# A change to a kernel

A Trainium2 kernel in Tile. Each change is traced through the code before it is run; then its result is given, and at the end why.

## The inputs

From the reference program:

~~~python
D_MODEL = 1024
BATCH = 1
SEQ = 256
DEPTH = 4
N_MIXERS = 3
D_FF = 2816
EPS = 1e-6
GDN_HEADS = 8
GDN_DK = 128
GDN_DV = 128
GDN_CONV = 4
GDN_CHUNK = 64
SC_WIDTH = 3
NSA_HEADS = 16
NSA_KV_HEADS = 4
NSA_GROUP = NSA_HEADS // NSA_KV_HEADS
NSA_DH = 64
CMP_BLOCK = 32
CMP_STRIDE = 16
CMP_HIDDEN = 256
SLC_BLOCK = 64
SLC_TOPK = 16
N_LOCAL = 2
WINDOW = 512
NSA_Q_BLOCK = 32
ROPE_THETA = 10000.0
NEG = -1e30
FORCE = 1e9
N_GDN = (DEPTH + 2) // 3
N_SC = (DEPTH + 1) // 3
N_NSA = DEPTH // 3
kernel_name = "hybrid_gdn_shortconv_nsa_macaron"
~~~

The reference program's inputs, by name, type and shape:

~~~text
x: float32 [1, 256, 1024]
positions: int32 [1, 256]
ffn_norm: float32 [4, 2, 1024]
ffn_w_gate_up: float32 [4, 2, 1024, 5632]
ffn_w_down: float32 [4, 2, 2816, 1024]
mixer_norm: float32 [4, 1024]
gdn_w_in: float32 [2, 1024, 4112]
gdn_conv_w: float32 [2, 4, 3072]
gdn_A_log: float32 [2, 8]
gdn_dt_bias: float32 [2, 8]
gdn_out_norm: float32 [2, 128]
gdn_w_out: float32 [2, 1024, 1024]
sc_w_in: float32 [1, 1024, 3072]
sc_conv_w: float32 [1, 3, 1024]
sc_w_out: float32 [1, 1024, 1024]
nsa_w_in: float32 [1, 1024, 2608]
nsa_q_norm: float32 [1, 64]
nsa_k_norm: float32 [1, 3, 64]
nsa_cmp_pe: float32 [1, 2, 32, 64]
nsa_cmp_w1: float32 [1, 2, 2048, 256]
nsa_cmp_b1: float32 [1, 2, 256]
nsa_cmp_w2: float32 [1, 2, 256, 64]
nsa_cmp_b2: float32 [1, 2, 64]
nsa_w_out: float32 [1, 1024, 1024]
~~~

## The kernel

This version passes the check below. Parts that the changes do not touch are left out, as marked.

~~~python
from contextlib import ExitStack
import concourse.bass as bass
import concourse.tile as tile
from concourse import mybir
from concourse._compat import with_exitstack
F32 = mybir.dt.float32
F32R = mybir.dt.float32r
BF16 = mybir.dt.bfloat16
I32 = mybir.dt.int32
AF = mybir.ActivationFunctionType
OP = mybir.AluOpType
AX = mybir.AxisListType
D = 1024
S = 256
DFF = 2816
KT = D // 128
# ... lines 17 to 23 left out
class Weights:
    ROOM, LOADS = 6, 4
    def __init__(self, tc, ctx):
        self.nc = tc.nc
        self.raw_pool = ctx.enter_context(tc.tile_pool(name="raw", bufs=self.LOADS))
        self.part_pool = ctx.enter_context(tc.tile_pool(name="parts", bufs=self.ROOM))
        self.srcs, self.halves, self.last, self.kept = [], [], {}, set()
        self.raw, self.parts = {}, {}
        self.loaded = self.high = self.low = self.retired = self.freed = 0
    def add(self, srcs, halves):
        first, piece = len(self.srcs), len(self.halves) // 2
        self.srcs += srcs
        for n, view in halves:
            self.last[first + n] = len(self.halves)
            self.halves.append((first + n, view))
        return list(range(piece, len(self.halves) // 2))
    def keep(self, srcs):
        first = len(self.srcs)
        self.srcs += srcs
        self.kept.update(range(first, len(self.srcs)))
        return list(range(first, len(self.srcs)))
# ... lines 45 to 50 left out
    def free(self):
        while self.freed < self.loaded and self.freed not in self.kept and self.last[self.freed] < self.low:
# ... lines 53 to 61 left out
    def load(self):
        while self.loaded < min(self.freed + self.LOADS, len(self.srcs)):
            src = self.srcs[self.loaded]
            raw = self.view(self.raw_pool.tile([128, 2048], F32, name="raw"), src.shape[1:])
# ... lines 66 to 75 left out
    def hi(self):
# ... lines 77 to 79 left out
        raw = self.half(g)
        self.parts[g] = [self.view(self.part_pool.tile([128, 1024], F32R, name=x), raw.shape[1:])
                         for x in ("whi", "wlo")]
        self.nc.scalar.activation(self.parts[g][0], raw, AF.Copy)
# ... lines 84 to 91 left out
    def ahead(self, i):
        while self.high < min(2 * i + 2, len(self.halves), self.retired + self.ROOM):
# ... lines 94 to 98 left out
        while self.low < self.high:
# ... lines 100 to 110 left out
def kernel_body(ctx, tc, plan, a, out):
    nc = tc.nc
    ctx.enter_context(tc.manual_schedule())
    const = ctx.enter_context(tc.tile_pool(name="const", bufs=1))
    big = ctx.enter_context(tc.tile_pool(name="big", bufs=1))
    work = ctx.enter_context(tc.tile_pool(name="work", bufs=2))
    psum = ctx.enter_context(tc.tile_pool(name="psum", bufs=1, space=bass.MemoryType.PSUM))
    W = Weights(tc, ctx)
    def bank(tag="acc"):
        return psum.tile([128, 512], F32, name=tag, tag=tag, bufs=4)
    def mid():
        return bank("mid")
    def b8(dt, name, shape=(KT, S)):
        return big.tile([128, *shape], dt, name=name, tag="b8", bufs=10)
    def t2(name, shape=(2, S), dt=F32):
        return work.tile([128, *shape], dt, name=name, tag="t2", bufs=8)
# ... lines 127 to 138 left out
        return ids
    def add_cols(w, c0, n):
        w = w.rearrange("(k p) n -> p k n", p=128)
        ids = []
        for c in range(c0, c0 + n, 512):
            ids += W.add([w[:, h:h + 4, c:c + 512] for h in (0, 4)],
                         [(h, lambda r, s=s: r[:, :, s * 256:(s + 1) * 256]) for s in range(2) for h in range(2)])
        return ids
    def add_wide(w, c):
        w = w.rearrange("(k p) n -> p k n", p=128)
        return W.add([w[:, h:h + 4, c:c + 512] for h in (0, 4)],
                     [(h, lambda r, s=s: r[:, 2 * s:2 * s + 2]) for h in range(2) for s in range(2)])
    steps = []
    for kind, layer, i in plan:
        if kind == "ffn":
            steps.append((add_pairs(a["ffn_w_gate_up"][layer, i]), add_rows(a["ffn_w_down"][layer, i], DFF)))
        if kind == "gdn":
            w = a["gdn_w_in"][i]
            steps.append((add_pairs(w[:, :2 * D]), add_pairs(w[:, 2 * D:4 * D]), add_rows(a["gdn_w_out"][i], D)))
        if kind == "nsa":
# ... lines 159 to 165 stand in the diff
            steps.append((add_pairs(w[:, D:]), add_cols(w, 0, D), add_rows(a["sc_w_out"][i], D)))
    W.load()
    ij = const.tile([128, 128], I32, name="ij")
    nc.gpsimd.iota(ij, pattern=[[1, 128]], base=0, channel_multiplier=-1)
    ident = const.tile([128, 128], F32, name="ident")
    nc.vector.tensor_scalar(ident, ij, 0.0, None, op0=OP.is_equal)
    ones = const.tile([128, 128], F32, name="ones")
    nc.vector.memset(ones, 1.0)
    neghalf = const.tile([128, 16], F32, name="neghalf")
    nc.vector.memset(neghalf, -0.5)
    x = const.tile([128, KT, S], F32, name="x")
    xin = b8(F32, "xin", (2, D))
    nc.scalar.dma_start(xin, a["x"][0].rearrange("(t p) d -> p t d", p=128))
    norm_rows = t2("norm_rows", (128,))[:96]
    nc.scalar.dma_start(norm_rows[:64], a["ffn_norm"].rearrange("l i (k p) -> (l i k) p", p=128))
    nc.scalar.dma_start(norm_rows[64:], a["mixer_norm"].rearrange("l (k p) -> (l k) p", p=128))
    p = bank()
    nc.tensor.transpose(p[:, :96], norm_rows, ident[:96, :96])
    norms = const.tile([128, 96], F32, name="norms")
    nc.vector.tensor_copy(norms, p[:, :96])
    for k in range(0, KT, 2):
        p = bank().rearrange("p (k t) -> p k t", k=2)
        for kk in range(2):
            for t in range(2):
                nc.tensor.transpose(p[:, kk, t * 128:(t + 1) * 128],
                                    xin[:, t, (k + kk) * 128:(k + kk + 1) * 128], ident)
# ... lines 192 to 194 left out
    def norm_start():
        n = Normed()
        n.hi, n.lo = b8(F32R, "xhi"), b8(F32R, "xlo")
        n.sq = b8(F32, "sq")
        return n
    def norm_hi(n, k, col):
        for kk in (k, k + 1):
            nc.scalar.activation(n.hi[:, kk], x[:, kk], AF.Copy, scale=norms[:, col + kk:col + kk + 1])
# ... lines 203 to 210 left out
    def norm_sums(n):
# ... lines 212 to 214 left out
        n.r = work.tile([128, 2], F32, name="rcol")
        nc.vector.tensor_scalar(n.r, p[:, :2], 1.0 / D, EPS, op0=OP.mult, op1=OP.add)
        nc.gpsimd.tensor_tensor(n.r, n.r, neghalf[:, :2], op=OP.pow)
    def norm_rows(n):
        dg = t2("dg", (2, 128))
        for t in range(2):
            nc.vector.tensor_scalar(dg[:, t], ident, n.r[:, t:t + 1], None, op0=OP.mult)
# ... lines 222 to 224 left out
        n.rb = work.tile([128, S], F32, name="rb")
        nc.vector.tensor_copy(n.rb, p)
    def mm3(o, w, x, first, last):
        nc.tensor.matmul(o, w[0], x[0], start=first, stop=False, skip_group_check=True)
        nc.tensor.matmul(o, w[0], x[1], start=False, stop=False, skip_group_check=True)
        nc.tensor.matmul(o, w[1], x[0], start=False, stop=last, skip_group_check=True)
    def pair(tag="acc"):
        return bank(tag).rearrange("p (s t) -> p s t", s=2)
    def rest(steps):
        while True:
# ... lines 235 to 238 left out
    def add_rows_steps(pieces, inputs, ktiles, scale, next_col):
        outs = [pair("mid") for _ in range(4)]
        nn = None
        for q, j in enumerate(pieces):
            last = q == len(pieces) - 1
# ... lines 244 to 246 left out
            for kk, m in ([(kk, m) for m in range(0, KT, 2) for kk in range(2)] if last else
# ... lines 248 to 250 left out
                for s in range(2):
                    sl = slice((m + s) * 128, (m + s + 1) * 128)
                    mm3(outs[m // 2][:, s], (hi[:, sl], lo[:, sl]), inputs(k), k == 0 and s == 0, k == ktiles - 1)
                if last and kk == 1:
                    nc.vector.scalar_tensor_tensor(x[:, m:m + 2], outs[m // 2], scale, x[:, m:m + 2],
# ... lines 256 to 270 left out
    def two_cols(j, acc, ks, n):
        for k in ks:
# ... lines 273 to 275 left out
            for s in range(2):
                mm3(acc[:, s], (hi[:, s], lo[:, s]), (n.hi[:, k], n.lo[:, k]), k == 0 and s == 0, k == KT - 1)
    def dense(j, n, between=None):
        acc = pair()
        W.use(j)
        two_cols(j, acc, range(4), n)
        if between:
            between()
        two_cols(j, acc, range(4, KT), n)
        W.retire(j)
        return acc
    def two_first(pieces, n):
        accs = [dense(pieces[0], n), pair()]
        W.use(pieces[1])
        for k in range(KT):
# ... lines 291 to 294 left out
            if k == 4:
                norm_rows(n)
                W.ahead(pieces[0] + 3)
            two_cols(pieces[1], accs[1], [k], n)
        W.retire(pieces[1])
        W.ahead(pieces[1] + 3)
        return accs
    def ffn(pieces, n, next_col, loads):
        gu, dn = pieces
        hh, hl = [], []
        def tail(m, acc):
# ... lines 306 to 308 left out
            nc.vector.tensor_mul(t, acc[:, 0], n.rb)
# ... lines 310 to 315 left out
            nc.vector.tensor_mul(h, acc[:, 1], sr)
            if m % 8 == 0:
                hh.append(b8(F32R, "hhi"))
                hl.append(b8(F32R, "hlo"))
            hi, lo = hh[m // 8][:, m % 8], hl[m // 8][:, m % 8]
            nc.scalar.activation(hi, h, AF.Copy)
            W.lo()
            nc.vector.tensor_sub(lo, h, hi)
        accs = two_first(gu, n)
        for m in range(2):
            tail(m, accs[m])
        for m in range(2, FT):
            acc = dense(gu[m], n)
            tail(m, acc)
# ... lines 330 to 333 left out
    def sc_consts():
# ... lines 335 to 337 left out
        nc.tensor.transpose(p[:, :24], sc_rows, ident[:24, :24])
        nc.vector.tensor_copy(sc_taps, p[:, :24])
    def sc(pieces, n, next_col):
        cx, bs, outs = pieces
        sc_consts()
        y = b8(F32, "sc_y")
        zh, zl = b8(F32R, "sc_zh"), b8(F32R, "sc_zl")
        def tail(m, acc, rb2):
# ... lines 346 to 348 left out
            nc.vector.tensor_mul(t, acc[:, 0], rb2)
            nc.vector.tensor_mul(c, acc[:, 1], t)
            W.lo()
            yc = t2("t_y")[:, 0]
            nc.scalar.activation(yc, c, AF.Copy, scale=sc_taps[:, 16 + m:17 + m])
# ... lines 354 to 359 left out
        accs = two_first(cx, n)
        rb2 = work.tile([128, S], F32, name="rb2", bufs=1)
        nc.vector.tensor_mul(rb2, n.rb, n.rb)
        for m in range(2):
            tail(m, accs[m], rb2)
        for m in range(2, KT):
            tail(m, dense(cx[m], n), rb2)
        for m in range(0, KT, 2):
            acc = dense(bs[m // 2], n)
            W.hi()
            z = t2("t_z")
            nc.vector.tensor_mul(z, acc, y[:, m:m + 2])
            W.hi()
            nc.scalar.activation(zh[:, m:m + 2], z, AF.Copy)
# ... lines 374 to 376 left out
        return add_rows_out(outs, lambda k: (zh[:, k], zl[:, k]), KT, 1.0, next_col)
# ... lines 378 to 380 left out
    dram = ctx.enter_context(tc.tile_pool(name="dram", bufs=1, space=bass.MemoryType.DRAM))
    def small(name, shape, dt=F32):
        return work.tile([128, *shape], dt, name=name, bufs=1)
    def gdn_masks():
# ... lines 385 to 413 left out
        if not hasattr(G, "identb"):
            G.identb = const.tile([128, 128], BF16, name="identb")
            nc.vector.tensor_copy(G.identb, ident)
# ... lines 417 to 419 left out
    def gdn_loads(g, i):
# ... lines 421 to 428 left out
        on = small("onorm", (1,))
# ... lines 430 to 434 left out
        p = mid()
        nc.tensor.transpose(p[:, :96], rows, ident[:96, :96])
# ... lines 437 to 439 left out
        nc.scalar.activation(g.ab[0], wab, AF.Copy)
        nc.vector.tensor_sub(g.ab[1], wab, g.ab[0])
        g.on = small("onhalf", (1,))
        nc.vector.tensor_scalar(g.on, on, 0.5, None, op0=OP.mult)
    def gdn_decays(g, n):
        p = mid()[:16, :S]
# ... lines 446 to 448 left out
        nc.scalar.activation(c, p, AF.Copy)
        yield
        p = mid()[:, :32].rearrange("p (t c) -> p t c", t=2)
        for t in range(2):
            nc.tensor.transpose(p[:, t], c[:, t * 128:(t + 1) * 128], ident[:16, :16])
# ... lines 454 to 482 left out
        nc.gpsimd.tensor_mul(g.g, q, eA[:, None, :].to_broadcast([128, 2, 8]))
        yield
        p = mid()[:, :32].rearrange("p (x t h) -> p x t h", x=2, t=2)
# ... lines 486 to 500 left out
    def tiles(j, n, engine=None):
        acc = pair()
        W.use(j)
        for k in range(KT):
            if k:
                yield
            two_cols(j, acc, [k], n)
            converted(k, engine)
        W.retire(j)
        return [acc]
    class Dense:
        def __init__(self, work):
            self.tails, self.done = [], 0
            self.steps, self.finished = self.run(work), False
        def run(self, work):
            for products, tail in work:
                acc = yield from products
                self.tails.append(tail(acc))
# ... lines 519 to 522 left out
        def fill(self, steps):
            for _ in range(steps):
                next(self.steps, None)
                self.done += 1
                self.pump()
        def until(self, step):
            self.fill(max(0, step - self.done))
        def meet(self, condition):
            while not condition():
                self.fill(1)
            print("met", self.done)
        def products(self):
            for _ in self.steps:
                self.done += 1
                self.pump()
    def l2(name, shape=(2, S), dt=F32):
        return work.tile([128, *shape], dt, name=name, tag="l2", bufs=5)
# ... lines 540 to 542 left out
    def conv_silu(t, taps, tiles, o):
        for s, m in enumerate(tiles):
            nc.scalar.activation(o[:, s], t[:, s], AF.Copy, scale=taps[:, 72 + m:73 + m])
        yield from wait(2)
# ... lines 547 to 551 left out
        yield from wait(4)
        nc.scalar.activation(t, o, AF.Tanh, scale=0.5)
        yield from wait(2)
        nc.vector.scalar_tensor_tensor(o, t, 1.0, o, op0=OP.add, op1=OP.mult)
    def four(tag="mid"):
        return bank(tag).rearrange("p (x c) -> p x c", x=4)
    def gdn(pieces, n, next_col, g):
        qk, vg, outs = pieces
# ... lines 560 to 562 left out
        for half in range(2):
            h = Gdn()
            h.ready, h.values = False, 0
            h.ga = b8(F32, "ga", (4, 2, 2, 128))
            k = b8(F32, "gk", (4, 4, 128))
            h.kE, h.kd, h.qd, h.g0 = (k[:, q] for q in range(4))
            H.append(h)
        def scaled(acc):
            while not hasattr(n, "rb"):
                yield
            t = t2("g_t")
            nc.vector.tensor_mul(t, acc, n.rb[:, None, :].to_broadcast([128, 2, S]))
            yield
            return t
        def head_in(h, acc):
            t = yield from scaled(acc)
            o = l2("g_qk")
            yield from conv_silu(t, g.taps, (h, 8 + h), o)
            yield from wait(3)
            QK[h] = o
        def head_mid(h):
            x, f = QK[h], H[h // 4]
            e = h % 4
            pk = mid().rearrange("p (t s c) -> p t s c", t=2, s=2)
            for t in range(2):
                for s in range(2):
                    nc.tensor.transpose(pk[:, t, s], x[:, s, t * 128:(t + 1) * 128], ident)
            pg = mid()[:, :256].rearrange("p (t c) -> p t c", t=2)
            for t in range(2):
                nc.tensor.matmul(pg[:, t], g.g[:, t, h:h + 1].to_broadcast([128, 128]), G.tri,
                                 start=t == 0, stop=False, skip_group_check=True)
            pa = mid().rearrange("p (t s c) -> p t s c", t=2, s=2)
            for t in range(2):
                c = slice(t * 128, (t + 1) * 128)
# ... lines 597 to 603 left out
            nc.scalar.activation(f.kd[:, e], pk[:, 0, 1], AF.Copy, scale=g.ekd[:, h:h + 1])
            nc.scalar.activation(f.kE[:, e], pk[:, 1, 1], AF.Copy, scale=g.egc[:, h:h + 1])
            nc.gpsimd.tensor_mul(f.qd[:, e], x[:, 0, 128:], eb)
            yield
            nc.tensor.matmul(pg, G.identb, G.neg, start=False, stop=True, skip_group_check=True)
# ... lines 609 to 611 left out
            nc.vector.tensor_mul(f.ga[:, e], pa, dm[:, :, None, :].to_broadcast([128, 2, 2, 128]))
            yield
        def vg_in(m, acc):
            h, e = H[m // 4], m % 4
            t = yield from scaled(acc)
            th, o = t2("g_th", (S,)), t2("g_v", (1, S))
            nc.scalar.activation(th, t[:, 1], AF.Tanh, scale=0.5)
            nc.vector.scalar_tensor_tensor(h.gates[e // 2][:, e % 2], th, 1.0, t[:, 1], op0=OP.add, op1=OP.mult)
            yield from conv_silu(t[:, :1], g.taps, (16 + m,), o)
            yield from wait(3)
            p = bank()[:, :256].rearrange("p (t c) -> p t c", t=2)
            for t in range(2):
                nc.tensor.transpose(p[:, t], o[:, 0, t * 128:(t + 1) * 128], ident)
            yield
            for t in range(2):
                nc.scalar.activation(h.v[:, 2 * e + t], p[:, t], AF.Copy, scale=h.sv[:, 2 * e + t:2 * e + t + 1])
            h.values += 1
        def lanes(q):
            h = H[q]
            i = b8(F32, "gi", (2, 8, 128))
            h.iv, h.ivt = i[:, 0], i[:, 1]
            w = b8(F32, "gv", (16, 128))
            h.v, h.S, h.u0 = w[:, :8], w[:, 8:12], None
            h.gates = [h.g0.rearrange("p (s t) c -> p s (t c)", s=2),
# ... lines 636 to 645 left out
            nc.vector.tensor_mul(h.B, h.B, nD[:, :, None].to_broadcast([128, 8, 128]))
            db = dram.tile([4, 8, 32, 32], F32, name="db", bufs=2)
            di = dram.tile([4, 8, 32, 32], F32, name="di", bufs=2)
            for b in range(4):
                r = slice(32 * b, 32 * b + 32)
# ... lines 651 to 657 left out
            V, T = X[:, 0], X[:, 1].rearrange("p e c -> p (e c)")
            nc.gpsimd.tensor_copy(V, G.eye32)
            yield from wait(3)
# ... lines 661 to 664 left out
            yield from wait(6)
            M = M.rearrange("p x (y c) -> p (x y) c", c=32)
            for k in range(31):
                e, c = k // 4 + 1, 31 - k
                t = T[:, :e * c].rearrange("p (e c) -> p e c", c=c)
                nc.gpsimd.tensor_mul(t, M[:, k:k + 1, k + 1:].to_broadcast([128, e, c]),
                                     V[:, :e, k:k + 1].to_broadcast([128, e, c]))
# ... lines 672 to 676 left out
            yield from wait(4)
            for b in range(4):
                r = slice(32 * b, 32 * b + 32)
                nc.sync.dma_start(h.iv[r, :, r], di[b].rearrange("h e c -> e h c"))
            yield from wait(16 if q == 0 else 10)
            h.ready = True
        def merges(q, tag):
# ... lines 684 to 686 left out
            for x in range(2):
                p = four(tag)
                for y in range(4):
                    nc.tensor.transpose(p[:, y], iv[x][:, y], ident)
                nc.scalar.activation(ivt[x], p, AF.Copy)
            yield
            for mask, last in ((G.m1, False), (G.m2, True)):
                pt = []
                for x in range(2):
                    p = four(tag)
# ... lines 697 to 699 left out
                    nc.vector.tensor_mul(pt[x], p, mask[:, None, :].to_broadcast([128, 4, 128]))
                yield
                for x in range(2):
                    p = four(tag)
                    for y in range(4):
                        nc.tensor.matmul(p[:, y], pt[x][:, y], iv[x][:, y], start=True, stop=True)
                    if not last:
                        p2 = four(tag)
# ... lines 708 to 712 left out
        def scan(q, tag):
# ... lines 714 to 717 left out
            def every(f):
                p = four(tag)
# ... lines 720 to 723 left out
            nc.vector.tensor_mul(v[:, :, 0], p, D[:, :, 0, None].to_broadcast([128, 4, 128]))
            p = every(lambda e, o: nc.tensor.matmul(o, h.kE[:, e], iv[:, 2 * e + 1], start=True, stop=True))
            nc.scalar.activation(wT, p, AF.Copy, scale=-1.0)
            yield
            p = every(lambda e, o: nc.tensor.matmul(o, h.kd[:, e], v[:, e, 0], start=True, stop=True))
            nc.scalar.activation(h.S, p, AF.Copy)
# ... lines 730 to 735 left out
            nc.vector.tensor_mul(v[:, :, 1], p, D[:, :, 1, None].to_broadcast([128, 4, 128]))
# ... lines 737 to 743 left out
        def finish(q, t, tag):
# ... lines 745 to 753 left out
            for e in range(4):
                nc.scalar.activation(o[:, e], h.o[t][:, e], AF.Copy, scale=rf[:, e:e + 1])
            yield
            p = four(tag)
            for e in range(4):
                nc.tensor.transpose(p[:, e], o[:, e], ident)
            c = slice(t * 128, (t + 1) * 128)
            for m in range(2):
                og = o[:, 2 * m:2 * m + 2]
                nc.vector.scalar_tensor_tensor(og, p[:, 2 * m:2 * m + 2], g.on, h.gates[m][:, :, c],
                                               op0=OP.mult, op1=OP.mult)
            if not z:
                z.extend((b8(F32R, "gzh"), b8(F32R, "gzl")))
            zh, zl = (y[:, 4 * q:4 * q + 4, c] for y in z)
            nc.scalar.activation(zh, o, AF.Copy)
            nc.vector.tensor_sub(zl, o, zh)
            yield
        dense = Dense([(tiles(qk[h], n, nc.gpsimd if h > 1 else None), lambda acc, h=h: head_in(h, acc[0])) for h in range(8)]
                      + [(tiles(vg[m], n), lambda acc, m=m: vg_in(m, acc[0])) for m in range(8)])
        dense.fill(10)
        norm_sums(n)
        dense.fill(2)
# ... lines 776 to 778 left out
        dense.fill(2)
        for _, steps in zip(decays, (2, 11, 2)):
            dense.fill(steps)
        for h in range(8):
            dense.meet(lambda: h in QK)
            for _, steps in zip(head_mid(h), (3, 3)):
                dense.fill(steps)
            if h % 4 == 3:
                dense.tails.append(lanes(h // 4))
                dense.pump()
        def during(chain, steps):
            for _ in chain:
                dense.fill(steps)
        dense.meet(lambda: H[0].ready)
        during(merges(0, "mid"), 2)
        dense.meet(lambda: H[0].values == 4)
# ... lines 795 to 800 left out
        during(outputs(0, "mid"), 2)
        dense.products()
        rows = add_rows_steps(outs, lambda k: (z[0][:, k], z[1][:, k]), KT, 1.0, next_col)
# ... lines 804 to 808 left out
        while not (H[1].ready and H[1].values == 4):
            dense.pump()
            filled(1)
        for chain, steps in ((merges(1, "acc"), 1), (outputs(1, "acc"), 1)):
# ... lines 813 to 817 left out
    def nsa_loads(g, i):
# ... lines 819 to 836 left out
        nc.scalar.activation(g.wg[0], w, AF.Copy)
        nc.vector.tensor_sub(g.wg[1], w, g.wg[0])
        p = mid()
        nc.tensor.transpose(p[:, :32], rows[:32, 0], ident[:32, :32])
        nc.tensor.transpose(p[:, 32:36], rows[:4, 1], ident[:4, :4])
        g.pe = small("npe", (36,))
        nc.vector.tensor_copy(g.pe, p[:, :36])
        if not hasattr(G, "identb"):
            G.identb = const.tile([128, 128], BF16, name="identb")
            nc.vector.tensor_copy(G.identb, ident)
# ... lines 847 to 850 left out
        g.cneg = small("ncneg", (2, 16))
        nc.vector.tensor_scalar(g.cneg, im, 0.0, -1e30, op0=OP.is_lt, op1=OP.mult)
        g.any = small("nany", (2,))
        nc.vector.tensor_scalar(g.any, im[:, :, 0], 0.0, None, op0=OP.is_ge)
# ... lines 855 to 857 left out
        T = l2("nang", (8, 32 * 2))
# ... lines 859 to 861 left out
        ang, n, v, sn, cs = (T[:, q].rearrange("p (t f) -> p t f", t=2) for q in range(1, 6))
# ... lines 863 to 870 left out
        nc.vector.scalar_tensor_tensor(cs, v, -1.0, v, op0=OP.mult, op1=OP.max)
        nc.vector.tensor_scalar(cs, cs, -1.0, PI / 2, op0=OP.mult, op1=OP.add)
        nc.scalar.activation(sn, v, AF.Sin)
        nc.scalar.activation(cs, cs, AF.Sin)
        yield
        c = b8(F32, "nsa_c", (1792,))
        g.rope = c[:, :768].rearrange("p (q x t d) -> p q x t d", q=3, x=2, t=2)
        g.vc = c[:, 768:1792].rearrange("p (g x d) -> p g x d", g=4, x=4)
        for q, w in ((0, 0), (1, 2), (2, 3)):
            for h in range(2):
                own, other = (g.rows[:, w, None, 32 * x:32 * x + 32].to_broadcast([128, 2, 32]) for x in (h, 1 - h))
                f = slice(32 * h, 32 * h + 32)
                nc.vector.tensor_mul(g.rope[:, q, 0, :, f], cs, own)
                nc.vector.scalar_tensor_tensor(g.rope[:, q, 1, :, f], sn, 2.0 * h - 1.0, other,
                                               op0=OP.mult, op1=OP.mult)
        nc.vector.tensor_mul(g.rows[:, 1], g.rows[:, 1], g.rows[:, 0])
        nc.gpsimd.memset(g.vc, 0.0)
    def wide(js, n, engine=None):
        accs = [bank(), bank()]
        for q, j in enumerate(js):
            W.use(j)
            for kk in range(4):
                k = 4 * q + kk
                wh, wl = W.part(j, kk)
                for t in range(2):
                    if k or t:
                        yield
                    xh, xl = (v[:, k, t * 128:(t + 1) * 128] for v in (n.hi, n.lo))
                    nc.tensor.matmul(accs[t], xh, wh, start=k == 0, stop=False)
                    nc.tensor.matmul(accs[t], xh, wl, start=False, stop=False)
                    nc.tensor.matmul(accs[t], xl, wh, start=False, stop=k == KT - 1)
                    converted(2 * kk + t, engine)
# ... lines 903 to 909 stand in the diff
        def gate_products():
            p = bank()[:48, :S]
            for k in range(KT):
                if k:
                    yield
                mm3(p, [v[:, k] for v in g.wg], (n.hi[:, k], n.lo[:, k]), k == 0, k == KT - 1)
            return p
        def gates_in(acc):
            c = t2("gate_rows", (S,))[:48]
            nc.scalar.activation(c, acc, AF.Copy)
            rh = small("nrh", (2,))
            nc.vector.tensor_scalar(rh, n.r, 0.5, None, op0=OP.mult)
            yield from wait(2)
            p = mid()[:, :96].rearrange("p (t c) -> p t c", t=2)
            for t in range(2):
                nc.tensor.transpose(p[:, t], c[:, t * 128:(t + 1) * 128], ident[:48, :48])
            yield
            for t in range(2):
                nc.scalar.activation(gates[:, t], p[:, t].rearrange("p (h x) -> p h x", x=3), AF.Tanh,
# ... lines 929 to 934 stand in the diff
            while not hasattr(n, "rb"):
                yield
            ev = t2("ev")
            nc.vector.tensor_mul(ev, acc, n.rb[:, None, :].to_broadcast([128, 2, S]))
            yield from wait(2)
            nc.gpsimd.dma_start(kv2[:64, s, 1::2], ev[64:])
            nc.gpsimd.dma_start(kv2[64:, s, 0::2, :S - 1], ev[:64, :, 1:])
            nc.scalar.activation(kv2[:64, s, 0::2], ev[:64], AF.Copy)
            nc.scalar.activation(kv2[64:, s, 1::2, :S - 1], ev[64:, :, 1:], AF.Copy)
            yield from wait(8 if s == 0 else 10)
            while s and "blk" not in ready:
                yield
            for h in range(2):
                src = kv2[:, s, :, 16 * h:16 * h + 240].rearrange("p g (c m l) -> p g c m l", c=15, l=2)[..., 0]
                pe = g.pe[:, None, 16 * s + 8 * h:16 * s + 8 * h + 8].to_broadcast([128, 15, 8])
                for q in range(4):
                    nc.vector.tensor_add(blk[h][:, :, q].rearrange("p m c -> p c m"), src[:, q], pe)
                yield
            ready.add(("blk", s))
        def compress(s, ws):
            while ("blk", s) not in ready:
                yield
            ph = mid()[:, :128].rearrange("p (x c) -> p x c", x=2)
# ... lines 958 to 966 stand in the diff
                W.release(ws[h])
            ready.add("blk")
            return ph
        hk = small("nhk", (2, 60))
        kc2 = small("nkc2", (4, 2, 16))
        def compressed(s, ph):
            z = t2("cz", (4, 2, 60))
            v, u, w = z[:, 0], z[:, 1], z[:, 2]
            for x in range(2):
                nc.vector.tensor_scalar(v[:, x], ph[:, x, :60], g.pe[:, 32 + 2 * s + x:33 + 2 * s + x], None, op0=OP.add)
            nc.vector.tensor_mul(u, v, v)
            nc.vector.tensor_scalar(u, u, 0.044715, 1.0, op0=OP.mult, op1=OP.add)
            nc.vector.tensor_mul(u, u, v)
            yield
            nc.scalar.activation(w, u, AF.Tanh, scale=GELU)
            yield from wait(2)
            if s == 0:
                nc.vector.scalar_tensor_tensor(hk, w, 1.0, v, op0=OP.add, op1=OP.mult)
                yield from wait(2)
                p = mid()
# ... lines 987 to 997 left out
                yield from wait(2)
                nc.vector.scalar_tensor_tensor(kc[:, 1], kc[:, 0], ms, g.rows[:60, 1], op0=OP.mult, op1=OP.mult)
                nc.vector.tensor_copy(kc[:, 0], kc[:, 1])
                nc.vector.memset(kc2, 0.0)
                yield from wait(2)
                p = mid()
                nc.tensor.transpose(p[:, :60], kc, ident[:60, :60])
                yield
                for x in range(2):
                    r = slice(64 * x, 64 * x + 64)
                    nc.vector.tensor_copy(kc2[r, :, x, :15], p[r, :60].rearrange("p (g c) -> p g c", c=15))
            else:
                nc.vector.scalar_tensor_tensor(w, w, 1.0, v, op0=OP.add, op1=OP.mult)
                hv = []
                for x in range(2):
# ... lines 1013 to 1015 left out
                    nc.vector.tensor_copy(hv[x][..., :15], h.to_broadcast([128, 4, 4, 15]))
                yield from wait(2)
                p = mid()[:, :256].rearrange("p (g d) -> p g d", g=4)
# ... lines 1019 to 1023 left out
                for x in range(4):
                    r = slice(32 * x, 32 * x + 32)
                    nc.vector.scalar_tensor_tensor(g.vc[r, :, x], p[r], 0.5,
                                                   g.rows[r, 5, None, :].to_broadcast([32, 4, 64]),
                                                   op0=OP.mult, op1=OP.add)
            ready.add(("compressed", s))
        kv = b8(F32, "kv", (2, 2, 512))
        kr = small("nkr", (2, 2, 4))
        kT = [b8(F32R, x, (2, 4, S)) for x in ("kTh", "kTl")]
        def root(r, t, scale):
# ... lines 1034 to 1036 left out
            yield from wait(3)
            nc.vector.tensor_scalar(r, r, n.r[:, t:t + 1], scale, op0=OP.mult, op1=OP.mult)
        def rotate(src, cos, sin, shape):
            c, b = t2("rot_c", shape[1:]), t2("rot_s", shape[1:])
            nc.vector.tensor_mul(c, src, cos.to_broadcast(shape))
            half = [*shape[:-1], 32]
            for h in range(2):
                f, o = slice(32 * h, 32 * h + 32), slice(32 - 32 * h, 64 - 32 * h)
                nc.vector.tensor_mul(b[..., f], src[..., o], sin[..., f].to_broadcast(half))
            return c, b
        def twice(x):
            return x[:, :, None, :].to_broadcast([128, 4, 2, 64])
        def branch_in(br, accs):
            for t in range(2):
                nc.scalar.activation(kv[:, t, br, :256], accs[t][:, :256], AF.Copy)
                nc.scalar.activation(kv[:, t, br, 256:], accs[t][:, 256:], AF.Copy, scale=n.r[:, t:t + 1])
                sq = t2("ksq", (4, 64))
                nc.scalar.activation(sq, accs[t][:, :256].rearrange("p (g d) -> p g d", d=64), AF.Square)
                yield from wait(2)
                nc.vector.tensor_reduce(kr[:, t, br], sq, axis=AX.X, op=OP.add)
                yield
            while br == 0:
                if ("kr", 1) in ready:
                    return
                yield
            for t in range(2):
                yield from root(kr[:, t], t, 1.0)
# ... lines 1064 to 1066 left out
                for b in range(2):
                    d = t2("kdup", (4, 2, 64))
                    nc.vector.tensor_mul(d, twice(y[:, b]),
                                         kr[:, t, b, :, None, None].to_broadcast([128, 4, 2, 64]))
                    yield from wait(2)
                    p = four()
                    for h in range(4):
                        nc.tensor.transpose(p[:, h], d[:, h], ident)
                    yield
                    c = slice(t * 128, (t + 1) * 128)
                    nc.scalar.activation(kT[0][:, b, :, c], p, AF.Copy)
                    yield
                    nc.vector.tensor_sub(kT[1][:, b, :, c], p, kT[0][:, b, :, c])
            ready.add(("kr", 1))
        Q = {}
        def queries_in(b, accs):
            f = Q[b] = Gdn()
            f.qr = b8(F32R, "qr", (8, S))
            qs = b8(F32, "qs", (2048,))
            f.qs = qs[:, :1024].rearrange("p (g t) -> p g t", t=S)
            f.pc = qs[:, 1024:1536].rearrange("p (t g c) -> p t g c", t=2, g=2)
            for t in range(2):
                c = slice(t * 128, (t + 1) * 128)
                x = accs[t].rearrange("p (h d) -> p h d", d=64)
                sq = t2("qsq", (8, 64))
                nc.scalar.activation(sq, x, AF.Square)
                yield
                r = work.tile([128, 8], F32, name="nqr")
                nc.vector.tensor_reduce(r, sq, axis=AX.X, op=OP.add)
                yield from root(r, t, 0.125)
                q = t2("qs", (8, 64))
                nc.vector.tensor_mul(q, x, r[:, :, None].to_broadcast([128, 8, 64]))
                y, sn = rotate(q, g.rope[:, 0, 0, t, None, :], g.rope[:, 0, 1, t, None, :], [128, 8, 64])
                yield from wait(2)
                p = four()
                for h in range(4):
                    nc.tensor.transpose(p[:, h], q[:, 2 * h:2 * h + 2], ident)
                yield
                nc.scalar.activation(f.qs[:, :, c], p, AF.Copy)
                nc.vector.tensor_add(y, y, sn)
                d = [t2("qd", (4, 2, 64), F32R) for _ in range(2)]
                for m in range(2):
                    ym = y[:, 4 * m:4 * m + 4]
                    nc.scalar.activation(d[m][:, :, 0], ym, AF.Copy)
                    nc.vector.tensor_sub(d[m][:, :, 1], ym, d[m][:, :, 0])
                yield from wait(3)
                for m in range(2):
                    p = four()
                    for h in range(4):
                        nc.tensor.transpose(p[:, h], d[m][:, h].bitcast(F32), ident)
                    yield
                    nc.scalar.activation(f.qr[:, 4 * m:4 * m + 4, c], p, AF.Copy)
# ... lines 1119 to 1170 stand in the diff
        zero = small("zero", (1,), BF16)
        nc.vector.memset(zero, 0.0)
        tag = "mid"
        def scores(h, t, x):
            nk = 128 * (t + 1)
            p = pair(tag)
            q = Q[h // 2].qr[:, 4 * (h % 2) + x, t * 128:(t + 1) * 128]
            nc.tensor.matmul(p[:, :, :nk], q, kT[0][:, :, h, :nk], start=True, stop=False, skip_group_check=True)
            nc.tensor.matmul(p[:, :, :nk], q, kT[1][:, :, h, :nk], start=False, stop=False, skip_group_check=True)
            nc.tensor.matmul(p[:, :, nk - 128:nk], G.identb, g.neg[:, None, :].to_broadcast([128, 2, 128]),
                             start=False, stop=True, skip_group_check=True)
            nm, sm = work.tile([128, 2], F32, name="nnm", bufs=4), work.tile([128, 2], F32, name="nsm", bufs=4)
            nc.vector.tensor_reduce(nm, p[:, :, :nk], axis=AX.X, op=OP.max, negate=True)
            e = P[h, t, x] = t2("np")
            for b in range(2):
                nc.scalar.activation(e[:, b, :nk], p[:, b, :nk], AF.Exp, bias=nm[:, b:b + 1],
                                     accum_out=sm[:, b:b + 1])
            yield
            nc.vector.reciprocal(sm, sm)
            nc.vector.tensor_mul(sm, sm, gates[:, t, 4 * h + x, 1:])
            for b in range(2):
                nc.vector.tensor_scalar(e[:, b, :nk], e[:, b, :nk], sm[:, b:b + 1], None, op0=OP.mult)
        def turned(h, t, x):
            e = P.pop((h, t, x))
            pt = bank(tag).rearrange("p (b k c) -> p b k c", b=2, k=2)
            for b in range(2):
                for k in range(t + 1):
                    nc.tensor.transpose(pt[:, b, k], e[:, b, k * 128:(k + 1) * 128], ident)
            o = PT[h, t, x] = t2("npt", (2, 2, 128))
            if x % 2:
                nc.vector.tensor_copy(o[:, :, :t + 1], pt[:, :, :t + 1])
            else:
                nc.scalar.activation(o[:, :, :t + 1], pt[:, :, :t + 1], AF.Copy)
        def values(h, t, x):
            if (t, x) == (0, 0):
                PO[h] = pair()
                nc.tensor.matmul(PO[h], G.identb, zero[:, :1, None].to_broadcast([128, 2, S]), start=True, stop=False,
                                 skip_group_check=True)
            c = slice(t * 128, (t + 1) * 128)
            o = PO[h][64 * (x % 2):64 * (x % 2) + 64, x // 2, c]
            pt = PT.pop((h, t, x))
            for b in range(2):
# ... lines 1213 to 1230 stand in the diff
                dense.meet(lambda: ("queries", 1) in ready)
# ... lines 1232 to 1239 stand in the diff
            if 1 <= q <= len(items):
                next(running.pop(0), None)
            if 2 <= q < len(items) + 2:
# ... lines 1243 to 1251 stand in the diff
    cols = []
    for kind, layer, i in plan:
        cols.append((layer * 2 + i) * 8 if kind == "ffn" else 64 + layer * 8)
    cols.append(None)
    n = norm_start()
    for k in range(0, KT, 2):
        norm_hi(n, k, cols[0])
        norm_lo(n, k, cols[0])
    norm_squares(n)
    W.ahead(2)
    def loads_of(kind, i):
        return gdn_loads(g, i) if kind == "gdn" else nsa_loads(g, i) if kind == "nsa" else iter(())
    g = Gdn()
    rest(loads_of(plan[0][0], plan[0][2]))
    for q, (kind, layer, i) in enumerate(plan):
        if kind == "ffn":
            then = (plan[q + 1:q + 2] or plan[:1])[0]
            n = ffn(steps[q], n, cols[q + 1], loads_of(then[0], then[2]))
        if kind == "gdn":
            n = gdn(steps[q], n, cols[q + 1], g)
# ... lines 1272 to 1275 left out
    for t in range(2):
        for h in range(2):
            p = bank()
            for k in range(4):
                nc.tensor.transpose(p[:, k * 128:(k + 1) * 128], x[:, 4 * h + k, t * 128:(t + 1) * 128], ident)
# ... lines 1281 to 1293 left out
def build(inputs, plan=PLAN):
# ... lines 1295 to 1297 left out
    from concourse import mybir as _mybir
# ... lines 1299 to 1305 left out
    outs = [nc.dram_tensor(f"out_{i}_dram", shape, _mybir.dt.from_np(_np.dtype(dtype)),
                           kind="ExternalOutput").ap() for i, (shape, dtype) in enumerate(_OUTS)]
    with _tile.TileContext(nc) as tc:
        kernel_body(tc, plan, args, outs[0])
    return nc, arrays
def kernel(**inputs):
    from concourse.bass_utils import run_bass_kernel_spmd as _run
# ... lines 1313 to 1315 left out
~~~

## The check

Each version is built for the chip and then run in the instruction-level simulator with its race detector on. The run must end, and the outputs must be finite and agree with the reference within bounds. A version can fail by a data race, a semaphore race, a deadlock, NaN or inf, wrong values, a read of memory that it has not written, or a refusal by the build. The simulator fills memory that was never written with NaN and refuses most reads of bytes that still belong to an earlier tile. Tile gives a tile its slot at its first write; tiles of one tag take their slots in the order in which the code first writes them, while other ready work may be reordered; a deadlock over slots is found when the kernel is built.

## Change 1, to the kernel above

~~~diff
--- before.py
+++ after.py
@@ -159,7 +159,7 @@
             w = a["nsa_w_in"][i]
             w1 = a["nsa_cmp_w1"][i].rearrange("s (h m p) n -> s h p m n", h=2, p=128)
             steps.append((add_wide(w, 1536), add_wide(w, 2048), add_wide(w, 0), add_cols(w, 1024, 512),
-                          W.keep([w1[0, 0], w1[0, 1]]), add_wide(w, 512), W.keep([w1[1, 0], w1[1, 1]]),
+                          add_wide(w, 512), W.keep([w1[0, 0], w1[0, 1]]), W.keep([w1[1, 0], w1[1, 1]]),
                           add_rows(a["nsa_w_out"][i], D)))
         if kind == "sc":
             w = a["sc_w_in"][i]
@@ -903,7 +903,7 @@
             W.retire(j)
         return accs
     def nsa(pieces, n, next_col, g):
-        sel, win, q0, cc, w1k, q1, w1v, outs = pieces
+        sel, win, q0, cc, q1, w1k, w1v, outs = pieces
         ready = set()
         gates = small("ngates", (2, 16, 3))
         r2 = small("nr2", (2,))
@@ -929,6 +929,7 @@
                                      scale=rh[:, t:t + 1])
             yield
             nc.vector.tensor_scalar(gates, gates, 0.5, 0.5, op0=OP.mult, op1=OP.add)
+            ready.add("gates")
         kv2 = b8(F32, "kv2", (2, 4, S))
         blk = [l2("blk", (8, 4, 15)) for _ in range(2)]
         def cc_in(s, acc):
@@ -958,9 +959,9 @@
             for h in range(2):
                 w1 = W.plain(ws[h])
                 for x in range(2):
-                    if h + x:
-                        yield
                     for m in range(8):
+                        if m % 4 == 0 and h + x + m:
+                            yield
                         nc.tensor.matmul(ph[:, x, :60], w1[:, m, x * 128:(x + 1) * 128],
                                          blk[h][:, m].rearrange("p g c -> p (g c)"), start=h + x + m == 0,
                                          stop=h == 1 and m == 7, skip_group_check=True)
@@ -1119,52 +1120,55 @@
             ready.add(("queries", b))
             while ("compressed", 1) not in ready or ("compressed", 0) not in ready:
                 yield
-            for t in range(2):
-                yield from compressed_weights(b, t)
+            yield from compressed_weights(b)
             ready.add(("pc", b))
-        def compressed_weights(b, t):
+        def compressed_weights(b):
             f = Q[b]
-            p = mid()[:, :128].rearrange("p (h c) -> p h c", c=16)
-            for i in range(4):
-                nc.tensor.matmul(p[:, 2 * i:2 * i + 2], f.qs[:, i, t * 128:(t + 1) * 128], kc2[:, 2 * b + i // 2],
-                                 start=True, stop=True)
-            s = t2("cs", (8, 16))
-            yield
-            nc.vector.tensor_add(s, p, g.cneg[:, t, None, :].to_broadcast([128, 8, 16]))
-            m = work.tile([128, 8], F32, name="ncm")
+            p = mid()[:, :256].rearrange("p (t h c) -> p t h c", t=2, c=16)
+            for t in range(2):
+                for i in range(4):
+                    nc.tensor.matmul(p[:, t, 2 * i:2 * i + 2], f.qs[:, i, t * 128:(t + 1) * 128],
+                                     kc2[:, 2 * b + i // 2], start=True, stop=True)
+            s = t2("cs", (2, 8, 16))
+            yield
+            for t in range(2):
+                nc.vector.tensor_add(s[:, t], p[:, t], g.cneg[:, t, None, :].to_broadcast([128, 8, 16]))
+            m = work.tile([128, 2, 8], F32, name="ncm", bufs=1)
             nc.vector.tensor_reduce(m, s, axis=AX.X, op=OP.max)
-            nc.vector.tensor_sub(s, s, m[:, :, None].to_broadcast([128, 8, 16]))
-            pc = t2("pc", (8, 32))
+            nc.vector.tensor_sub(s, s, m[:, :, :, None].to_broadcast([128, 2, 8, 16]))
+            pc = t2("pc", (2, 8, 32))
             nc.gpsimd.memset(pc, 0.0)
             yield
             nc.scalar.activation(s, s, AF.Exp)
             yield
             nc.vector.tensor_reduce(m, s, axis=AX.X, op=OP.add)
             nc.vector.reciprocal(m, m)
-            nc.vector.scalar_tensor_tensor(m, gates[:, t, 8 * b:8 * b + 8, 0], g.any[:, t:t + 1], m,
-                                           op0=OP.mult, op1=OP.mult)
-            nc.vector.tensor_mul(pc[:, :, :16], s, m[:, :, None].to_broadcast([128, 8, 16]))
+            for t in range(2):
+                nc.vector.scalar_tensor_tensor(m[:, t], gates[:, t, 8 * b:8 * b + 8, 0], g.any[:, t:t + 1], m[:, t],
+                                               op0=OP.mult, op1=OP.mult)
+            nc.vector.tensor_mul(pc[..., :16], s, m[:, :, :, None].to_broadcast([128, 2, 8, 16]))
             yield from wait(2)
-            p = mid()[:, :256].rearrange("p (g c) -> p g c", g=2)
-            for h in range(2):
-                nc.tensor.transpose(p[:, h], pc[:, 4 * h:4 * h + 4], ident)
-            yield
-            nc.scalar.activation(f.pc[:, t], p, AF.Copy)
+            p = four()
+            for t in range(2):
+                for h in range(2):
+                    nc.tensor.transpose(p[:, 2 * t + h], pc[:, t, 4 * h:4 * h + 4], ident)
+            yield
+            nc.scalar.activation(f.pc, p.rearrange("p (t g) c -> p t g c", t=2), AF.Copy)
         def cc_item(s):
             return tiles(cc[s], n), lambda acc: cc_in(s, acc[0])
         dense = Dense([(wide(sel, n, nc.gpsimd), lambda accs: branch_in(0, accs)),
                        (wide(win, n, nc.gpsimd), lambda accs: branch_in(1, accs)),
                        (wide(q0, n, nc.gpsimd), lambda accs: queries_in(0, accs)),
                        (gate_products(), gates_in), cc_item(0), cc_item(1),
+                       (wide(q1, n, nc.gpsimd), lambda accs: queries_in(1, accs)),
                        (compress(0, w1k), lambda ph: compressed(0, ph)),
-                       (wide(q1, n, nc.gpsimd), lambda accs: queries_in(1, accs)),
                        (compress(1, w1v), lambda ph: compressed(1, ph))])
         dense.fill(10)
         norm_sums(n)
         dense.fill(2)
         norm_rows(n)
         nc.vector.scalar_tensor_tensor(r2, n.r, 1.0 / 64, n.r, op0=OP.mult, op1=OP.mult)
-        dense.meet(lambda: ("queries", 0) in ready and ("kr", 1) in ready)
+        dense.meet(lambda: ("queries", 0) in ready and ("kr", 1) in ready and "gates" in ready)
         z = []
         items = [(h, t, x) for h in range(4) for t in range(2) for x in range(4)]
         P, PT, PO = {}, {}, {}
@@ -1213,18 +1217,18 @@
                 for k in range(t + 1):
                     nc.tensor.matmul(o, kv[:, k, b, 256 + 64 * h:320 + 64 * h], pt[:, b, k], start=False,
                                      stop=False, skip_group_check=True)
-            if (t, x) == (1, 3):
-                for q in range(2):
-                    for y in range(2):
-                        nc.tensor.matmul(PO[h][:, y, q * 128:(q + 1) * 128], g.vc[:, h, 2 * y:2 * y + 2],
-                                         Q[h // 2].pc[:, q, h % 2], start=False, stop=True, skip_group_check=True)
-                if not z:
-                    z.extend((b8(F32R, "nzh"), b8(F32R, "nzl")))
-                hs = slice(2 * h, 2 * h + 2)
-                nc.scalar.activation(z[0][:, hs], PO[h], AF.Copy)
-                nc.vector.tensor_sub(z[1][:, hs], PO[h], z[0][:, hs])
+        def head_out(h):
+            for q in range(2):
+                for y in range(2):
+                    nc.tensor.matmul(PO[h][:, y, q * 128:(q + 1) * 128], g.vc[:, h, 2 * y:2 * y + 2],
+                                     Q[h // 2].pc[:, q, h % 2], start=False, stop=True, skip_group_check=True)
+            if not z:
+                z.extend((b8(F32R, "nzh"), b8(F32R, "nzl")))
+            hs = slice(2 * h, 2 * h + 2)
+            nc.scalar.activation(z[0][:, hs], PO[h], AF.Copy)
+            nc.vector.tensor_sub(z[1][:, hs], PO[h], z[0][:, hs])
         rows = add_rows_steps(outs, lambda k: (z[0][:, k], z[1][:, k]), KT, 1.0, next_col)
-        taken = 0
+        taken, done = 0, 0
         running = []
         for q in range(len(items) + 3):
             if q == 16:
@@ -1232,8 +1236,6 @@
             if q == 19:
                 dense.meet(lambda: not dense.tails)
                 tag = "acc"
-            if q == 10:
-                dense.meet(lambda: ("pc", 0) in ready)
             if q < len(items):
                 running.append(scores(*items[q]))
                 next(running[-1])
@@ -1243,9 +1245,12 @@
                 turned(*items[q - 2])
             if 3 <= q:
                 values(*items[q - 3])
+            while 8 * done + 10 <= q and ("pc", done // 2) in ready:
+                head_out(done)
+                done += 1
             if dense.tails or not dense.finished:
                 dense.fill(3)
-            elif tag == "acc" and taken < 8 * ((q - 4) // 8):
+            elif tag == "acc" and taken < 8 * done:
                 next(rows)
                 taken += 1
         return rest(rows)
~~~

### Trace

1. The hunks, in order.
 - Steps list: the kept sources `w1[0,*]` move behind `add_wide(w, 512)`, which alters the raw-tile load order (`raw`, 4 slots).
 - Unpacking in `nsa`: `q1` and `w1k` swap to match.
 - `gates_in`: adds `"gates"` to `ready`.
 - `compress`: yields every 4 matmuls instead of every 8.
 - `compressed_weights`: both `t` in one pass. PSUM `mid` takes 256 and then 512 columns, `s` and `pc` double in `t2`, and `ncm` becomes `[128,2,8]` with `bufs=1`.
 - Dense list: `q1` goes before `compress(0)`. The `meet` also asks for `"gates"`.
 - `values`: its tail becomes `head_out`, called from the loop. The meet on `("pc", 0)` at `q == 10` goes, and `taken` follows `done`.

2. Source order. `sel`, `win`, `q0` and `cc` take sources 0 to 7, `q1` 8 and 9, `w1k` 10 and 11, `w1v` 12 and 13, `outs` 14 onward. `load` runs to `freed + 4`, and `free` stops at a kept source. With `freed` at 10, sources 10 to 13 are present, so both compressions have weights. Source 14 needs `freed >= 11`, hence a release of `w1k`, which now comes after `q1`. Whether a conversion of `outs` can be asked for during `q1` with source 14 absent depends on left-out lines 77 to 79, 94 to 98 and `converted`. No finding rests on that.

3. `compress`. The condition `m % 4 == 0 and h + x + m` is zero only for the first matmul, so there are 8 chunks and 7 yields. The `start` condition still holds for exactly one matmul of `ph`, and the other three regions begin with clear bits and overwrite. The Trainium skill states this for groups of disjoint columns in a bank whose first matmul alone has `first_mm`. The numbers stay the same.

4. Shapes in `compressed_weights`. `p` is 2·8·16 = 256 fp32, half a bank. `s` is 1 KiB and `pc` 2 KiB, no more than a `t2` tile of (2,256). The reduce takes [128,2,8,16] to [128,2,8]. The second bank takes four 128-column transposes, 512 fp32, exactly one bank. `f.pc` is (t g c) and `p` is viewed `(t g) c`, so the indices agree. GpSimd touches only `pc` in SBUF. All operands are legal.

5. Is `gates` written before its readers? The meet now demands `"gates"`, added after the final `tensor_scalar`. `scores` and `compressed_weights` read later in program order. Closed by `ready.add("gates")`.

6. `head_out`. Head 0 may go at q=10 (its last `values` is item 7, also at q=10), head 3 at q=34, the last trip. `("pc", done // 2)` guards `Q[..].pc`. At q=19 the meet empties the tails, so both `pc` flags exist by then. The `while` catches up if late. `PO[0]` and `PO[1]` can be open together, `PO[2]` first appears at q=19 after that meet. Rows advance only to `8 * done`. Nothing fails there.

7. Now `ncm` with one slot. Who uses it, and can two such tiles be alive? `queries_in(0)` and `queries_in(1)` both end with

 `while ("compressed", 1) not in ready or ("compressed", 0) not in ready: yield`

 followed by `compressed_weights(b)`. Both are tails pumped once per step, b=0 first. Inside, `m` is first written after the first yield (call it phase 1) and last read in phase 3 by the multiply into `pc`.

8. Timing, with S as the step at which `q1` returns and its tail begins. The tail yields per `t`: 1 after `sq`, at least 3 in `root`, 2, 1, 3, and 2 in the `m` loop, so 12. Two trips end at S+24, plus any yield in left-out lines 1034 to 1036.

9. The other side. `compress(0)` runs chunks S+1 to S+8 and adds `"blk"`. `cc_in(1)` adds `("blk", 1)` at about S+10. `compress(1)` runs S+11 to S+18. `compressed(1)` yields 1, 2, 2 and then at least one between its matmuls and PSUM reads, if left-out lines 1019 to 1023 follow the pattern. `("compressed", 1)` arrives at about S+24, so b=0 enters at about S+25. `compressed(0)` began at S+8 and ends near the same point or earlier.

10. So on the printed counts both tails enter `compressed_weights` in the same pump, or one apart. A collision is avoided only if b=1 enters at least two pumps later. If the compressions end later than S+24 by as much as the `q1` tail does, the tails line up exactly, since both sit at the same `while`.

11. Run the lockstep case. Pump A: b=0 issues matmuls into one `mid` bank, and b=1 into another. Pump A+1: b=0 issues its adds, `tensor_reduce(m)`, the subtract and the memset, and yields. Then b=1 issues its adds and its own `tensor_reduce(m)` on VectorE. That is the first write of the second `ncm` tile, and it needs the only slot. The slot is released after all accesses of b=0's `m`, among them `tensor_reduce(m, s, op=OP.add)`, `reciprocal` and the final multiply. These are issued in pump A+3, behind b=1's write, on the same VectorE queue. The skill gives VectorE a strict FIFO queue, and the kernel runs under `tc.manual_schedule()`. The write waits for instructions queued behind it: a cycle. The old `ncm` took the default of two slots from `work`, one per tail.

12. Do the `t2` slots add another cycle? In lockstep, `s` and `pc` of both tails make 4 live tiles, beside two or three `np` and one or two `npt`, against 8 slots. This is tight but does not close a cycle if slots come from any free one. `ncm` is the sharper fault.

13. Weighing. Races are unlikely because Tile orders conflicting accesses to its tiles, and values agree by steps 3 to 6. The single `ncm` slot with two tails released by the same two flags is met first, when the kernel is built. The doubt is hidden yields in `root`, which could set the tails two pumps apart. The forecast is a slot deadlock.

Verdict before the run: it deadlocks (chance of passing: 36 in 100).

### Result

The version deadlocked.

~~~text
DeadlockException: Deadlock detected!
Tile raw_15968 (needed by I-15969, InstDMACopy from kernel.py::68) is waiting for a slot of tag 'raw' (without tag= or offset=, a tile's tag is its name) of pool 'raw' (bufs=4); all of that tag's slots are held by raw_15389, raw_15453, raw_15559, raw_15637.
Tile ncm_15769 (needed by I-15770, InstTensorReduce from kernel.py::1137) is waiting for a slot of tag 'ncm' (without tag= or offset=, a tile's tag is its name) of pool 'work' (bufs=1); all of that tag's slots are held by ncm_15762.
If the tiles on a line above must be live at the same time, raise bufs= for their tag or give some of them another tag.
  line 1318, in kernel: nc, arrays = build(inputs)
  line 1313, in build: with _tile.TileContext(nc) as tc:
~~~

## Trying a fix

Step 11 found this fault: `ncm_15769`, first written by the reduce I-15770 at line 1137, wants the only `ncm` slot, held by `ncm_15762`. The `raw_15968` line is likely downstream. Each tail needs its own maxima; unused columns of its `cs` tile supply them without another slot or more SBUF.

~~~diff
--- before.py
+++ after.py
@@ -1130,9 +1130,10 @@
                     nc.tensor.matmul(p[:, t, 2 * i:2 * i + 2], f.qs[:, i, t * 128:(t + 1) * 128],
                                      kc2[:, 2 * b + i // 2], start=True, stop=True)
-            s = t2("cs", (2, 8, 16))
+            cs = t2("cs", (272,))
+            s = cs[:, :256].rearrange("p (t h c) -> p t h c", t=2, c=16)
             yield
             for t in range(2):
                 nc.vector.tensor_add(s[:, t], p[:, t], g.cneg[:, t, None, :].to_broadcast([128, 8, 16]))
-            m = work.tile([128, 2, 8], F32, name="ncm", bufs=1)
+            m = cs[:, 256:].rearrange("p (t h) -> p t h", t=2)
             nc.vector.tensor_reduce(m, s, axis=AX.X, op=OP.max)
             nc.vector.tensor_sub(s, s, m[:, :, :, None].to_broadcast([128, 2, 8, 16]))
~~~

Each tail now keeps `s` and `m` in one `cs` tile, and both end at the multiply into `pc`, so the `ncm` wait disappears and no lifetime grows. The tile takes 272 of the 512 fp32 that a `t2` slot holds. Two tails still need four `t2` tiles beside about four `np` and `npt`, exactly eight slots. That count and an independent `raw` cycle are the remaining risks; both look less likely than a pass. Chance of passing: 80 in 100.

The patched version passed the check.

The run confirms that giving each tail its own maxima removes the deadlock; the patched version was not run on a chip. The patch cures the fault for the check and gives up no printed overlap. "unused columns of its `cs` tile" is false: the failing tile had exactly 256 columns, all used by `s`, and the patch widens it to 272 inside the same `t2` slot. The pass also rules out an independent `raw` cycle.

## Why change 1 failed

A tile keeps its slot until its last access, so two tails that interleave inside `compressed_weights` need room for two sets of maxima, or the second tail's first write waits for instructions of the first tail that come after it in the order of a manually scheduled VectorE stream. The rule comes from the message and the code. Before the change `ncm` had the two slots that `work` gives by default, one per tail.

On a chip. The build stops while the instructions are being ordered, so no program exists and nothing reaches a chip.

The trace in hindsight. The forecast was right, and step 11 decided it. Its "final multiply. These are issued in pump A+3" is right: the yields after the matmuls, after the memset and after `Exp` put the last reduce and multiply three pumps after A.

Step 3 has two false details that do not change its result. It says "the other three regions begin with clear bits", but `ph[:, x, :60]` has only two regions, since both values of `h` add into the same columns, so only the region of x = 1 begins that way. Its yield condition is also false at every `m` that is not a multiple of 4, not only at the first matmul; the 8 chunks and 7 yields are right.

Steps 9 and 10 rested on left-out lines 1019 to 1023 and step 8 on 1034 to 1036; the result settles that the tails overlap enough. Step 2 left the `raw` order open: the message lists `raw` as blocked, but the patched version keeps the new source order and passes, so it is no separate fault. Step 12's doubt about `t2` is settled too, since the patched version takes the same number of `t2` tiles and holds them as long.

To carry over. When a change lowers the `bufs` of a tag, count the coroutines that can each hold a tile of that tag between its first write and its last access at the same time. If they outnumber the slots, and every holder's last access stands behind the waiting first write in an in-order stream, the build deadlocks.
